# A change to a kernel

A Trainium2 kernel in raw Bass. Each change is traced through the code before it is run; then its result is given, and at the end why.

## The inputs

From the reference program:

~~~python
D_MODEL = 2048
BATCH = 1
SEQ = 256
DEPTH = 1
MLA_HEADS = 8
MLA_Q_RANK = 512
MLA_KV_RANK = 256
MLA_NOPE_DIM = 128
MLA_ROPE_DIM = 64
MLA_QK_DIM = MLA_NOPE_DIM + MLA_ROPE_DIM
MLA_V_DIM = 128
MLA_WIDTH = MLA_HEADS * MLA_V_DIM
ROPE_THETA = 10000.0
Q_BLOCK = 128
NEG_INF = -1e30
GLA_HEADS = 4
GLA_VALUE_DIM = D_MODEL // 2
GLA_KEY_DIM = GLA_VALUE_DIM // 2
GLA_HEAD_K = GLA_KEY_DIM // GLA_HEADS
GLA_HEAD_V = GLA_VALUE_DIM // GLA_HEADS
GLA_GATE_RANK = 16
GLA_GATE_TAU = 16.0
GLA_CHUNK = 64
MIX_WIDTH = MLA_WIDTH + GLA_VALUE_DIM
IN_SPLITS = (MLA_Q_RANK, MLA_KV_RANK, MLA_ROPE_DIM,
             GLA_KEY_DIM, GLA_KEY_DIM, GLA_VALUE_DIM, GLA_GATE_RANK, GLA_VALUE_DIM)
IN_COLS = sum(IN_SPLITS)
D_FF = -(-8 * D_MODEL // (3 * 256)) * 256
N_MOD = 6
RMS_EPS = 1e-6
N_MEM = 256
NSA_HEADS = 16
NSA_GROUPS = 4
NSA_HPG = NSA_HEADS // NSA_GROUPS
HEAD_DIM = 64
NSA_WIDTH = NSA_HEADS * HEAD_DIM
KV_WIDTH = NSA_GROUPS * HEAD_DIM
CMP_LEN = 32
CMP_STRIDE = 16
def setup_inputs(seed=0):
    out = dict(first_inputs(seed))
    for name, value in second_inputs(seed + 1).items():
        if name != "x":
            out[name + "_2"] = value
    return out
def setup_inputs(seed=0):
    import zlib
    import numpy as np
    out = dict(_drawn_inputs(seed))
    spreads = {}
    factors = {'g_pre_mix': 2.747,
     'g_post_mix': 4.431,
     'g_q': 8.0,
     'g_kv': 7.691,
     'g_gla': 15.135,
     'g_pre_ffn': 4.171,
     'g_post_ffn': 18.768,
     'rel_bias_2': 2.868,
     'ln_mix_pre_2': 4.563,
     'ln_mix_post_2': 4.875,
     'ln_x_pre_2': 5.249,
     'ln_x_post_2': 14.878,
     'ln_mem_2': 3.442,
     'ln_ffn_pre_2': 3.566,
     'ln_ffn_post_2': 17.056,
     'cmp_pe_2': 24.174,
     'pool_scale_2': 5.413}
    for name, (base, spread) in spreads.items():
        noise = np.random.default_rng([zlib.crc32(name.encode()), seed]).standard_normal(out[name].shape)
        drawn = base * np.exp(spread * noise) if base else spread * noise
        out[name] = __import__('jax').numpy.asarray(drawn.astype(out[name].dtype))
    for name, factor in factors.items():
        out[name] = (out[name] * factor).astype(out[name].dtype)
    return out
~~~

## The kernel

This version passes the check below. Parts that the changes do not touch are left out, as marked.

~~~python
from contextlib import ExitStack, contextmanager
import numpy as np
import concourse.bass as bass
from concourse import mybir
F32 = mybir.dt.float32
F32R = mybir.dt.float32r
I32 = mybir.dt.int32
U32 = mybir.dt.uint32
ACT = mybir.ActivationFunctionType
ALU = mybir.AluOpType
AX = mybir.AxisListType
P = 128
SEQ, D, RB = 256, 2048, 2
KT = D // P
# ... lines 15 to 28 left out
ZW = Z_RG + GVAL
ZC, ZN = ZW // 8, 8
NH, NG, HD = 16, 4, 64
HPG = NH // NG
KVW = NG * HD
CL, CS, CHID = 32, 16, 128
# ... lines 35 to 52 left out
C_ID, C_TRI, C_BLK, C_ONE, C_FLIP, C_MASK, C_INVF = 0, 128, 256, 384, 512, 640, 1024
# ... lines 54 to 80 left out
class Slabs:
# ... lines 82 to 86 left out
    def loop(self, i, count, praw, plin):
        assert praw % 4 == 0 and plin % 2 == 0
        r, n = self.raw, self.lin
        self.i, self.praw, self.plin = i, praw, plin
        yield
        assert self.raw == r + praw and self.lin == n + plin, (self.raw - r, self.lin - n)
        self.i = None
        self.raw += praw * (count - 1)
        self.lin += plin * (count - 1)
    def plus(self, value, per):
        return value if self.i is None else self.i * per + value
    def raws(self, ahead=0):
        return self.plus(self.raw + ahead, self.praw)
# ... lines 100 to 103 left out
    def next(self, linear=True):
        self.raw += 1
        self.lin += linear
class Chain:
    def __init__(self, eng, sem):
        self.eng, self.sem, self.n = eng, sem, 0
    def __call__(self, ins):
        self.n += 1
        ins.then_inc(self.sem, 1)
# ... lines 113 to 115 left out
TURN_N = {name: n for name, n, _ in TURNS}
TURN0 = {name: sum(m[1] for m in TURNS[:k]) for k, (name, _, _) in enumerate(TURNS)}
GAIN0 = {name: sum(m[1] for m in TURNS[:k] if m[2] == 1) for k, (name, _, _) in enumerate(TURNS)}
HI0 = {name: sum(m[1] * (2 if m[2] == 2 else 1) for m in TURNS[:k]) for k, (name, _, _) in enumerate(TURNS)}
GAINED = {name for name, _, kind in TURNS if kind == 1}
# ... lines 121 to 123 left out
CHUNKS = [("xkv", 2), ("zin", ZN), ("uq", 3), ("uv", 2), ("wout", 4), ("zin2", 2 * Z2N), ("mix", 4), ("xq", 1), ("xo", 4)]
CHUNK0 = {name: sum(n for _, n in CHUNKS[:k]) for k, (name, _) in enumerate(CHUNKS)}
def build(nc, A, out):
    ctx = ExitStack()
    with ctx:
        named = {}
        def S(name):
            if name not in named:
                named[name] = ctx.enter_context(nc.semaphore(name))
            return named[name]
        base = [-(-nc.sbuf_base // 64) * 64]
        def sb(name, shape, dt=F32):
            t = nc.alloc_sbuf_tensor_at(name, shape, dt, offset=base[0])
            base[0] += -(-4 * int(np.prod(shape[1:])) // 32) * 32
            return t
        def at(name, shape, offset, dt=F32):
            return nc.alloc_sbuf_tensor_at(name, shape, dt, offset=offset)
        raw = sb("raw", [P, 4, 2048])
        wh = sb("wh", [P, 2, 2048], F32R)
        wl = sb("wl", [P, 2, 2048], F32R)
        X = sb("X", [P, RB, D])
        xt0 = base[0]
        XTh = sb("XTh", [P, KT, SEQ], F32R)
        xt1 = base[0]
        XTl = sb("XTl", [P, KT, SEQ], F32R)
        xkT = sb("xkT", [P, XH, SEQ])
        xv = sb("xv", [P, RB, XH * XD])
        zb = base[0]
        ZB = sb("ZB", [P, RB * Z2W])
        misc = base[0]
        MISC = sb("MISC", [P, 5120])
        CON = sb("CON", [P, CONST_W])
        vT = sb("vT", [P, P])
        bT = sb("bT", [P, P])
        modA = sb("modA", [P, 4, KT])
        gT = sb("gT", [P, KT])
        cT = sb("cT", [P, KT])
        nstat = sb("nstat", [P, len(NORMS), 3, RB])
        psq = sb("psq", [P, len(POST), RB, 4])
# ... lines 163 to 169 stand in the diff
        posi = sb("posi", [P, RB], I32)
        posf = sb("posf", [P, RB])
        assert base[0] <= nc.sbuf_usable_end, (base[0], nc.sbuf_usable_end)
        Z = at("Z", [P, RB, ZW], zb)
        Z2 = at("Z2", [P, RB, Z2W], zb)
        ROWB = at("ROWB", [P, RB, D], zb)
        MEM = at("MEM", [P, RB, D], zb + 4 * 4096)
        HROW = at("HROW", [P, RB, 512], zb + 4 * 4096)
        SIL = at("SIL", [P, RB, 512], zb + 4 * 5120)
        JUNK = at("JUNK", [P, D], zb + 4 * 8192)
        TMP = at("TMP", [P, 2, 512], zb + 4 * 10240)
        HTh = at("HTh", [P, 4, SEQ], zb + 4 * 11264, F32R)
        HTl = at("HTl", [P, 4, SEQ], zb + 4 * 12288, F32R)
        ACC = at("ACC", [P, D], zb + 4 * 13408)
# ... lines 184 to 188 left out
        G = at("G", [P, D], misc)
        assert xt1 - xt0 == 4 * 4096 and zb + 4 * 15360 <= misc
        PB = [ctx.enter_context(nc.psum_tensor(f"bank{b}", [P, 512], F32)) for b in range(8)]
# ... lines 192 to 194 left out
        ones = CON[:, C_ONE:C_ONE + P]
# ... lines 196 to 213 left out
        decay = sb("decay", [P, GH, NCH])
        ggla = at("ggla", [P, GV], zb + 4 * 12544)
        gst = sb("gst", [P, 3, GH, RB])
# ... lines 217 to 225 left out
        mst = sb("mst", [P, 4, 3, RB])
# ... lines 227 to 239 left out
        relrow = sb("relrow", [NH, REL_W])
        kcT = sb("kcT", [HD, NG, NCMP])
        vc = sb("vc", [NCMP, NG, HD])
        pcT = sb("pcT", [NCMP, 2, P])
        pc = sb("pc", [P, 4, 16])
        nst = sb("nst", [P, 8, 3, 3])
        nprob = sb("nprob", [P, 2, 512])
# ... lines 247 to 251 left out
        TMPP = at("TMPP", [P, 2, 512], misc + 4 * 1536)
# ... lines 253 to 257 left out
        W = {k: kview(A[k], None) for k in (
            "w_ada", "w_in", "w_uq", "w_uk", "w_uv", "w_out", "w_ffn_gate", "w_ffn_up", "w_ffn_down", "w_in_2",
# ... lines 260 to 263 left out
        slab_done, hi_made, slab_used, chunk_out = S("slab_done"), S("hi_made"), S("slab_used"), S("chunk_out")
        landed = [S(f"slab_landed{k}") for k in range(4)]
        @block.sync
        def _(sp):
            st = Slabs()
            def slab(src, parts, linear=True):
                r = st.raw
                if r >= 4:
                    sp.wait_ge(slab_done, st.raws(-3))
                n = int(np.prod(parts))
                dst = raw[:, r % 4, 0:n]
                if len(parts) == 2:
                    dst = dst.rearrange("p (t n) -> p t n", t=parts[0])
                if len(parts) == 3:
                    dst = dst.rearrange("p (g t n) -> p g t n", g=parts[0], t=parts[1])
                sp.dma_start(dst, src).then_inc(landed[r % 4], 16)
                st.next(linear)
            def ada(v, k):
                slab(W["w_ada"][:, k, v * D:(v + 1) * D], (D,), False)
            def cols(w, s, c0, width):
                slab(W[w][:, 4 * s:4 * s + 4, c0:c0 + width], (4, width))
            def load(name, dst, src, **how):
                sp.dma_start(dst, src, **how).then_inc(S(name), 16)
# ... lines 287 to 301 left out
            for k in range(4):
                ada(0, k)
            for c in range(2):
                for s in range(4):
                    cols("w_xkv_2", s, 512 * c, 512)
                    for k in range(3):
# ... lines 308 to 324 stand in the diff
            slab(W["w_uv"], (2, 1024))
            for k in range(KT):
                ada(4, k)
            for c in range(4):
                for s in range(4):
                    cols("w_out", s, 512 * c, 512)
                    ada(5, 4 * c + s)
            def ffn(gate, up, down):
                def part(w, j):
                    for s in range(4):
                        src = bass.ds(j * 512, 512) if st.i is not None else slice(j * 512, j * 512 + 512)
                        slab(W[w][:, 4 * s:4 * s + 4, src], (4, 512))
                def part_down(j):
                    for n in range(4):
                        src = bass.ds(j * 4, 4) if st.i is not None else slice(j * 4, j * 4 + 4)
                        slab(W[down][:, src, 512 * n:512 * n + 512], (4, 512))
                part(gate, 0)
                part(up, 0)
                with sp.Fori(0, FN - 1) as i, st.loop(i, FN - 1, 12, 12):
# ... lines 344 to 348 left out
            for c0, width in Z2_PARTS:
                with sp.Fori(0, Z2N // 2) as i, st.loop(i, Z2N // 2, 8, 8):
                    for c in range(2):
                        for s in range(4):
                            slab(W["w_in_2"][:, 4 * s:4 * s + 4, bass.ds(i * (2 * width) + (c0 + c * width), width)], (4, width))
            slab(wpool, (4, 2, 256))
            sp.wait_ge(S("x_added"), 4)
            sp.wait_ge(S("rel_out"), 16)
            load("rel_in", REL[:, :, :], bass.AP(rel_d.tensor, P - 1, [[REL_W - 1, P], [P * REL_W, NH], [1, SEQ]]))
# ... lines 358 to 361 left out
            sp.wait_ge(chunk_out, RB * CHUNK0["mix"])
# ... lines 363 to 366 left out
            sp.wait_ge(S("nsa_o"), 3 * NH * RB)
# ... lines 368 to 372 left out
            sp.wait_ge(S("pool_lo"), 2 * PG)
# ... lines 374 to 379 left out
            sp.wait_ge(S("x_added"), 6)
# ... lines 381 to 384 left out
            sp.wait_ge(S("x_added"), 8)
            load("gain_in", G[:, :], A["ln_ffn_post_2"].partition_broadcast(P))
            for r in range(RB):
                sp.wait_ge(S("x_added"), 9 + r)
                load("stored", out.rearrange("(r p) n -> p r n", p=P)[:, r, :], X[:, r, :])
            sp.wait_ge(S("stored"), 16 * RB)
        @block.scalar
        def _(act):
# ... lines 393 to 395 left out
            def hi(width=2048):
                act.wait_ge(landed[st.raw % 4], st.landed())
                if st.lin >= 2:
                    act.wait_ge(slab_used, st.lins(-1))
                act.activation(wh[:, st.lin % 2, 0:width], raw[:, st.raw % 4, 0:width], ACT.Copy).then_inc(hi_made, 1)
                st.next()
            def skip(n=1):
                for _ in range(n):
                    st.next(False)
            def norm_stats(name, src, n, ready=None):
                j = NORMS.index(name)
                for r in range(RB):
                    if ready is not None:
# ... lines 409 to 421 left out
            def post_root(name):
                j = NORMS.index(name)
                act.wait_ge(S("squared"), RB * j + RB)
                f(nstat[:, j, 1, :], nstat[:, j, 0, :], ACT.Sqrt, "rooted", scale=1.0 / D, bias=eps[:, 0:1])
# ... lines 426 to 430 left out
            def turn_hi(name, dst, k0=0, gain=None):
                for b in range(TURN_N[name]):
                    g = TURN0[name] + b
                    if gain is not None:
                        act.wait_ge(S("turned"), g + 1)
                        for k in range(2):
                            kt = 2 * b + k
                            f(dst[:, k0 + kt, :], PB[4 + g % 2][:, SEQ * k:SEQ * k + SEQ], ACT.Copy, "turn_hi",
# ... lines 439 to 446 left out
                    f(dst[:, k0 + 2 * b:k0 + 2 * b + 2, :].rearrange("p t n -> p (t n)"), src, ACT.Copy, "turn_hi")
            def chunk_evac(c, dst, width, scale=1.0, done=None, it=None):
                act.wait_ge(slab_used, done)
                for r in range(RB):
                    act.activation(dst(r), PB[2 * (c % 2) + r][:, 0:width], ACT.Copy, scale=scale).then_inc(chunk_out, 1)
            act.wait_ge(S("vec_out"), 2)
            f(cT[:, :], vT[:, V_C:V_C + 16], ACT.Silu, "c_gated")
            act.wait_ge(S("mem_in"), 16)
            act.wait_ge(S("zeroed"), 2)
            norm_stats("mem", lambda r: MEM[:, r, :], D)
            norm_rows("mem", lambda r: MEM[:, r, :], lambda r: ROWB[:, r, :])
            turn_hi("mem", XTh, gain=vT[:, V_LN_MEM:V_LN_MEM + KT])
            skip(4)
            hi()
            for s in range(4):
                skip(3)
                hi()
# ... lines 464 to 467 left out
            for s in range(3):
                skip(3)
                hi()
            skip(7)
            act.wait_ge(S("x_in"), 16)
            norm_stats("x", lambda r: X[:, r, :], D)
            act.wait_ge(S("turned"), TURN0["x"])
            norm_rows("x", lambda r: X[:, r, :], lambda r: ROWB[:, r, :])
# ... lines 476 to 486 stand in the diff
                    for r in range(RB):
                        act.activation(Z[:, r, bass.ds(i * (4 * ZC) + c * ZC, ZC)],
                                       PB[2 * (c % 2) + r][:, 0:ZC], ACT.Copy).then_inc(chunk_out, 1)
# ... lines 490 to 530 left out
                norm_rows(name, lambda r: Z[:, r, c0:c0 + n], lambda r: Z[:, r, c0:c0 + n], RB)
            turn_hi("cq", XTh, gain=vT[:, V_GQ:V_GQ + 4])
            turn_hi("ckv", XTh, 4, gain=vT[:, V_GKV:V_GKV + 2])
            act.wait_ge(S("angle"), 2 * RB)
# ... lines 535 to 540 stand in the diff
                           512, scale=QKD ** -0.5, done=st.lin - 1)
            for b in range(4):
                if b == 1:
                    hi()
# ... lines 545 to 547 left out
            for c in range(2):
                act.wait_ge(S("v_made"), c + 1) if c == 0 else act.wait_ge(slab_used, st.lins())
                for r in range(RB):
                    act.activation(vrow[:, r, 512 * c:512 * c + 512], PB[2 * ((CHUNK0["uv"] + c) % 2) + r][:, :],
# ... lines 552 to 573 left out
            skip(16)
            hi()
            turn_hi("o", XTh)
            for c in range(4):
                for s in range(4):
                    skip()
                    hi()
                chunk_evac(CHUNK0["wout"] + c, lambda r: ROWB[:, r, 512 * c:512 * c + 512], 512,
                           done=st.lin - 1)
                post_square("o", c, lambda r: act.wait_ge(chunk_out, RB * (CHUNK0["wout"] + c) + r + 1))
            post_root("o")
            def ffn(k, pre, added, more, gain=None):
                norm_stats(pre, lambda r: X[:, r, :], D, added)
# ... lines 587 to 589 left out
                def chunk(j):
                    for _ in range(4):
                        hi()
                    act.wait_ge(slab_used, st.lins(-1))
                    if not isinstance(j, int) or k or j:
                        act.wait_ge(S("h_made"), j * RB + b0)
                    for r in range(RB):
                        act.activation(SIL[:, r, :], PB[r][:, :], ACT.Silu).then_inc(S("silu_out"), 1)
                    for _ in range(3):
                        hi()
# ... lines 600 to 604 left out
                chunk(0)
                hi()
                hidden_hi(0)
                with act.Fori(0, FN - 1) as i, st.loop(i, FN - 1, 12, 12):
                    chunk(i + 1)
                    for _ in range(5):
                        hi()
                    hidden_hi(i + 1)
                y_all = 8 * (FN + 1) * (k + 1)
                for n in range(4):
                    if n < 3 or more:
                        hi()
# ... lines 617 to 623 left out
            norm_stats("z2", lambda r: X[:, r, :], D, 2)
            norm_rows("z2", lambda r: X[:, r, :], lambda r: ROWB[:, r, :])
            turn_hi("z2", XTh, gain=vT[:, V_LN_MIX:V_LN_MIX + KT])
            for c0, width in Z2_PARTS:
                with act.Fori(0, Z2N // 2) as i, st.loop(i, Z2N // 2, 8, 8):
                    for c in range(2):
                        for s in range(3):
                            hi(4 * width)
                        hi()
                        act.wait_ge(slab_used, st.lins(-1))
                        for r in range(RB):
                            act.activation(Z2[:, r, bass.ds(i * (2 * width) + (c0 + c * width), width)],
                                           PB[2 * (c % 2) + r][:, 0:width], ACT.Copy).then_inc(chunk_out, 1)
# ... lines 637 to 674 left out
            hi()
# ... lines 676 to 679 left out
            for c in range(4):
                for s in range(4):
                    hi()
            turn_hi("y", XTh)
            for c in range(4):
                for s in range(4):
                    hi()
                chunk_evac(CHUNK0["mix"] + c, lambda r: ROWB[:, r, 512 * c:512 * c + 512], 512,
                           done=st.lin - 1)
                post_square("mix", c, lambda r: act.wait_ge(chunk_out, RB * (CHUNK0["mix"] + c) + r + 1))
            post_root("mix")
            norm_stats("xq", lambda r: X[:, r, :], D, 4)
            norm_rows("xq", lambda r: X[:, r, :], lambda r: ROWB[:, r, :])
            turn_hi("xq", XTh, gain=vT[:, V_LN_X:V_LN_X + KT])
            for s in range(4):
                hi()
            chunk_evac(CHUNK0["xq"], lambda r: HROW[:, r, :], 512, scale=XD ** -0.5, done=st.lin - 1)
# ... lines 697 to 714 left out
            for c in range(4):
                hi()
                chunk_evac(CHUNK0["xo"] + c, lambda r: ROWB[:, r, 512 * c:512 * c + 512], 512,
                           done=st.lin - 1)
                post_square("xo", c, lambda r: act.wait_ge(chunk_out, RB * (CHUNK0["xo"] + c) + r + 1))
            post_root("xo")
            ffn(1, "f2", 6, False, vT[:, V_LN_FFN:V_LN_FFN + KT])
        @block.tensor
        def _(pe):
# ... lines 724 to 737 left out
            def slab_mm(banks, kts, width, first, last, lhs=None):
                hi_t, lo_t = lhs or (XTh, XTl)
                pe.wait_ge(slab_done, st.raws(1))
                n = len(kts)
                w = [t[:, st.lin % 2, 0:n * width].rearrange("p (t n) -> p t n", t=n) for t in (wh, wl)]
                for r in range(RB):
                    for q, k in enumerate(kts):
                        rows = slice(P * r, P * r + P)
                        out_ = PB[banks[r]][:, 0:width]
                        pe.matmul(out_, hi_t[:, k, rows], w[0][:, q, :], start=first and q == 0, stop=False)
                        pe.matmul(out_, hi_t[:, k, rows], w[1][:, q, :], start=False, stop=False)
# ... lines 749 to 755 stand in the diff
                    pe.wait_ge(chunk_out, RB * (c - 1))
# ... lines 757 to 763 stand in the diff
                pe.wait_ge(slab_done, st.raws())
                if v:
                    pe.wait_ge(S("mod_ready"), v)
                for k in range(KT):
                    mm = pe.matmul(PB[7][:, k:k + 1], ACC[:, P * k:P * k + P], ones[:, 0:1], start=True, stop=True)
                mm.then_inc(S("mod_sum"), 1)
            def gain_rows(banks):
                for b in range(4):
                    if b >= 2:
                        pe.wait_ge(S("g_out"), gain_rows.n + b - 1)
                    for k in range(4):
                        mm = pe.matmul(PB[banks[b % 2]][:, P * k:P * k + P],
                                       gT[:, 4 * b + k:4 * b + k + 1].broadcast_to([P, P]), ident, start=True, stop=True)
# ... lines 777 to 785 left out
            pe.wait_ge(S("rel_turned_out"), 1)
            pe.matmul(PB[3][0:NH, 0:SEQ], rbT[:, :], onehot[:, :], start=True, stop=True).then_inc(S("rel_made"), 1)
            turn("mem", lambda r, k: ROWB[:, r, P * k:P * k + P], lambda: pe.wait_ge(S("normed"), RB))
            turned_ready("mem")
# ... lines 790 to 796 stand in the diff
                for k in range(2):
                    for r in range(RB):
                        h = 2 * b + k
                        mm = pe.transpose(PB[4 + b][:, SEQ * k + P * r:SEQ * k + P * r + P], HROW[:, r, XD * h:XD * h + XD],
                                          ident)
# ... lines 802 to 822 stand in the diff
                mm = pe.transpose(PB[6][0:GR, P * r:P * r + P], Z[:, r, Z_AG:Z_RG], ident)
            mm.then_inc(S("a_turned"), 1)
            pe.wait_ge(S("gla_in"), 48)
            pe.wait_ge(S("a_out"), 1)
            for r in range(RB):
                pe.matmul(PB[r][:, :], aT[:, P * r:P * r + P], wgu[:, :], start=True, stop=False)
                pe.matmul(PB[r][:, :], ones[0:1, :], bgr[:, :], start=False, stop=True).then_inc(S("gate_in"), 1)
# ... lines 830 to 883 left out
            turn("cq", lambda r, k: Z[:, r, Z_CQ + P * k:Z_CQ + P * k + P], lambda: pe.wait_ge(S("normed"), RB * 3))
            turn("ckv", lambda r, k: Z[:, r, Z_CKV + P * k:Z_CKV + P * k + P], lambda: pe.wait_ge(S("normed"), RB * 4))
            turned_ready("cq")
# ... lines 887 to 892 stand in the diff
            for b in range(4):
                for k in range(2):
                    h = 2 * b + k
                    o = PB[4 + b][:, SEQ * k:SEQ * k + SEQ]
# ... lines 897 to 902 left out
            st.next()
            pe.wait_ge(slab_done, st.raws(1))
            w = [t[:, st.lin % 2, :].rearrange("p (t n) -> p t n", t=2) for t in (wh, wl)]
            for c in range(2):
                n = CHUNK0["uv"] + c
# ... lines 908 to 916 left out
            st.next()
# ... lines 918 to 923 left out
            pe.wait_ge(chunk_out, RB * CHUNK0["wout"])
# ... lines 925 to 964 left out
            for _ in range(16):
                st.next(False)
            mod_sum(4)
# ... lines 968 to 974 stand in the diff
                y0 = 8 * (FN + 1) * k
                turn(pre, lambda r, q: ROWB[:, r, P * q:P * q + P], lambda: pe.wait_ge(S("normed"), RB * n_normed))
                turned_ready(pre)
                pe.wait_ge(S("y_added"), y0 + 8)
                def gate_up(j):
                    for half in range(2):
# ... lines 981 to 983 left out
                        for s in range(4):
                            slab_mm((2 * half, 2 * half + 1), ALL[4 * s:4 * s + 4], 512, s == 0, s == 3)
# ... lines 986 to 1010 left out
                with pe.Fori(0, FN - 1) as i, st.loop(i, FN - 1, 12, 12):
# ... lines 1012 to 1015 left out
            pe.wait_ge(S("mod_ready"), 6)
# ... lines 1017 to 1020 left out
            for part, (_, width) in enumerate(Z2_PARTS):
                with pe.Fori(0, Z2N // 2) as i, st.loop(i, Z2N // 2, 8, 8):
                    for c in range(2):
                        chunk(c, ALL, width, free=i * 4 + RB * (CHUNK0["zin2"] + Z2N * part + c - 1))
            pe.wait_ge(S("cmp_in"), 64)
            pe.wait_ge(chunk_out, RB * CHUNK0["mix"])
# ... lines 1027 to 1116 left out
            pe.wait_ge(slab_done, st.raws(1))
# ... lines 1118 to 1127 left out
            st.next()
# ... lines 1129 to 1131 left out
            for c in range(4):
                if c >= 2:
                    pe.wait_ge(S("merged"), 3 * RB * (c - 1))
                for half in range(2):
                    for s in range(2):
                        k = 8 * half + 4 * s
                        slab_mm((4 * (c % 2) + 2 * half, 4 * (c % 2) + 2 * half + 1), ALL[k:k + 4], 512, s == 0, s == 1)
            turn("y", lambda r, k: Z2[:, r, P * k:P * k + P], lambda: pe.wait_ge(S("merged"), 3 * RB * 4))
            turned_ready("y")
            for c in range(4):
                chunk(CHUNK0["mix"] + c, ALL, 512)
            turn("xq", lambda r, k: ROWB[:, r, P * k:P * k + P], lambda: pe.wait_ge(S("normed"), RB * 7))
            turned_ready("xq")
            chunk(CHUNK0["xq"], ALL, 512)
            pe.wait_ge(chunk_out, RB * CHUNK0["xo"])
# ... lines 1147 to 1183 left out
            for c in range(4):
                chunk(CHUNK0["xo"] + c, [12, 13, 14, 15], 512)
            ffn(1, "f2", 8)
        @block.vector
        def _(dve):
            st = Slabs()
            link = Chain(dve, S("dve_step"))
            def tt(out_, a, b, op):
                return dve.tensor_tensor(out_, a, b, op)
            def lo(width=2048):
                dve.wait_ge(hi_made, st.lins(1))
# ... lines 1195 to 1206 stand in the diff
                ins.then_inc(slab_done, 1)
                st.next(False)
            def mod_fin(v):
                dve.wait_ge(S("mod_sum"), v + 1)
                if v in (0, 3):
                    tt(modA[:, (0, 0, 0, 2)[v], :], PB[7][:, 0:KT], bT[:, KT * v:KT * v + KT], ALU.add)\
                        .then_inc(S("mod_ready"), 1)
                elif v in (1, 4):
                    gain = vT[:, V_PRE_MIX:V_PRE_MIX + KT] if v == 1 else vT[:, V_PRE_FFN:V_PRE_FFN + KT]
                    link(tt(mtmp[:, :], PB[7][:, 0:KT], bT[:, KT * v:KT * v + KT], ALU.add))
                    dve.scalar_tensor_tensor(modA[:, 1 if v == 1 else 3, :], mtmp[:, :], 1.0, gain, ALU.add, ALU.mult)\
                        .then_inc(S("mod_ready"), 1)
                else:
                    gain = bT[:, 96:112] if v == 2 else bT[:, 112:128]
                    link(tt(mtmp[:, :], PB[7][:, 0:KT], bT[:, KT * v:KT * v + KT], ALU.add))
                    tt(gT[:, :], mtmp[:, :], gain, ALU.mult).then_inc(S("mod_ready"), 1)
# ... lines 1223 to 1226 left out
            def turn_lo(name, hi_t, lo_t, gain=None, shift=None, k0=0):
                n = TURN_N[name]
                def gained(b):
                    g = TURN0[name] + b
                    dve.wait_ge(S("turned"), g + 1)
                    for k in range(2):
                        kt = 2 * b + k
                        half = slice(SEQ * k, SEQ * k + SEQ)
                        ins = dve.tensor_scalar(TMP[:, g % 2, half], PB[4 + g % 2][:, half], gain[:, kt:kt + 1],
                                                shift[:, kt:kt + 1], ALU.mult, ALU.add)
                    ins.then_inc(S("gained"), 1)
                def rest(b):
                    g = TURN0[name] + b
                    dve.wait_ge(S("turn_hi"), HI0[name] + b + 1)
                    src = TMP[:, g % 2, :] if shift is not None else PB[4 + g % 2][:, :]
                    sl = (slice(None), slice(k0 + 2 * b, k0 + 2 * b + 2), slice(None))
                    tt(lo_t[sl].rearrange("p t n -> p (t n)"), src, f32(hi_t[sl].rearrange("p t n -> p (t n)")),
                       ALU.subtract).then_inc(S("turn_free"), 1)
                def gained_rest(b):
                    g = TURN0[name] + b
                    dve.wait_ge(S("turn_hi"), HI0[name] + 2 * b + 2)
                    for k in range(2):
                        kt = 2 * b + k
                        ins = dve.scalar_tensor_tensor(lo_t[:, k0 + kt, :], PB[4 + g % 2][:, SEQ * k:SEQ * k + SEQ],
                                                       gain[:, kt:kt + 1], f32(hi_t[:, k0 + kt, :]), ALU.mult, ALU.subtract)
                    ins.then_inc(S("turn_free"), 1)
                if shift is not None:
# ... lines 1254 to 1258 left out
                else:
                    for b in range(n):
                        rest(b) if gain is None else gained_rest(b)
            def norm_row2(name):
# ... lines 1263 to 1266 left out
                dve.tensor_scalar(ROWB[:, 1, :], src[:, 1, :], nstat[:, j, 2, 1:2], None, ALU.mult).then_inc(S("normed"), 1)
            def weigh(name, c):
                m = 4 * RB * POST.index(name) + RB * c
                for r in range(RB):
                    dve.wait_ge(S("part_sq"), m + r + 1)
                    y = ROWB[:, r, 512 * c:512 * c + 512]
                    tt(y, y, G[:, 512 * c:512 * c + 512], ALU.mult).then_inc(S("weighed"), 1)
            def add_normed(name):
                j, q = NORMS.index(name), POST.index(name)
                dve.wait_ge(S("part_sq"), 4 * RB * (q + 1))
                dve.tensor_reduce(nstat[:, j, 0, :], psq[:, q, :, :], AX.X, ALU.add).then_inc(S("squared"), RB)
# ... lines 1278 to 1281 left out
                for r in range(RB):
                    dve.scalar_tensor_tensor(X[:, r, :], ROWB[:, r, :], nstat[:, j, 2, r:r + 1], X[:, r, :], ALU.mult,
                                             ALU.add).then_inc(S("x_added"), 1)
            dve.memset(eps[:, :], EPS).then_inc(S("zeroed"), 1)
            dve.memset(one[:, :], 1.0).then_inc(S("zeroed"), 1)
            for k in range(2):
                dve.wait_ge(S("vec_turned"), k + 1)
                n = (126, P)[k]
                dve.tensor_copy((vT, bT)[k][:, 0:n], PB[k][:, 0:n]).then_inc(S("vec_out"), 1)
# ... lines 1291 to 1296 left out
            for k in range(4):
                ada(k)
            norm_row2("mem")
            turn_lo("mem", XTh, XTl, gain=vT[:, V_LN_MEM:V_LN_MEM + KT])
            for c in range(2):
                for s in range(4):
                    lo()
                    for k in range(3):
                        ada(3 * s + k + (4 if c == 0 else 0))
                if c == 0:
                    mod_fin(0)
                    dve.wait_ge(S("mod_ready"), 1)
            for k in range(12, KT):
                ada(k)
            dve.wait_ge(S("turned"), TURN0["x"])
            norm_row2("x")
            mod_fin(1)
# ... lines 1314 to 1334 stand in the diff
            link(dve.tensor_copy(posf[:, :], posi[:, :]))
            for r in range(RB):
                for k in range(2):
                    a, t, m = ropes[:, 0, :], ropes[:, 1, :], ropes[:, 2, :]
                    quarter = 0.25 if k == 0 else 0.0
                    link(dve.tensor_scalar(a, invf, posf[:, r:r + 1], None, ALU.mult))
                    link(dve.tensor_scalar(t, a, 1.0 / (2.0 * np.pi), quarter, ALU.mult, ALU.add))
                    link(dve.tensor_scalar(m, t, MAGIC, None, ALU.add))
                    link(dve.tensor_scalar(t, m, -MAGIC, None, ALU.add))
                    for q, part in enumerate(TWO_PI_PARTS):
                        src, dst = ((a, m), (m, a), (a, m))[q]
                        link(dve.scalar_tensor_tensor(dst, t, -part, src, ALU.mult, ALU.add))
                    link(dve.tensor_scalar(a, m, np.pi / 2 if k == 0 else 0.0, None, ALU.add))
# ... lines 1348 to 1357 stand in the diff
                tt(bcs[:, r, :], PB[6 + r][:, :], bcs[:, r, :], ALU.subtract).then_inc(S("left"), 1)
            for r in range(RB):
                q, k = Z[:, r, Z_QG:Z_KG], Z[:, r, Z_KG:Z_VG]
                dve.scalar_tensor_tensor(q, q, GK ** -0.5, eb[:, r, :], ALU.mult, ALU.mult).then_inc(S("decayed"), 1)
                dve.wait_ge(S("edec_out"), r + 1)
# ... lines 1363 to 1368 stand in the diff
                for k in range(2):
                    for r in range(RB):
                        ins = dve.copy_predicated(attT[:, 2 * b + k, r, :], tri.bitcast(U32),
                                                  PB[4 + b][:, SEQ * k + P * r:SEQ * k + P * r + P])
                ins.then_inc(S("att_masked"), 1)
            for m in range(3 * GH):
# ... lines 1375 to 1378 left out
                if n == 0:
                    dve.tensor_copy(states[:, h, 0, :], src).then_inc(S("stated"), 1)
                else:
# ... lines 1382 to 1387 stand in the diff
            for h in range(GH):
                for r in range(RB):
                    v, g = Z_VG + GV * h, Z_RG + GV * h
# ... lines 1391 to 1402 stand in the diff
                kr = Z[:, r, Z_KR:Z_QG].rearrange("p (h d) -> p h d", h=1)
                for x, n in ((qrow[r][:, :, NOPE:QKD], MH), (kr, 1)):
                    cos = cs[:, r, 0:1, :].broadcast_to([P, n, HALF])
# ... lines 1406 to 1408 left out
                    tt(t[0], x1, cos, ALU.mult)
                    tt(t[1], x2, sin, ALU.mult)
                    tt(t[2], x2, cos, ALU.mult)
                    link(tt(t[3], x1, sin, ALU.mult))
                    tt(x1, t[0], t[1], ALU.subtract).then_inc(S("roped_half"), 1)
                    tt(x2, t[2], t[3], ALU.add).then_inc(S("roped"), 1)
                    dve.wait_ge(S("roped"), 2 * r + (n == 1) + 1)
            for t in range(MH + 3):
                if t < MH:
                    ada(2 * t)
                    ada(2 * t + 1)
                h = t - 1
                if 0 <= h < MH:
# ... lines 1422 to 1424 left out
                    tt(prob[:, h % 2, :], PB[6 + h % 2][:, 0:3 * P], mask3, ALU.add).then_inc(S("masked"), 1)
# ... lines 1426 to 1430 left out
                if 0 <= h < MH:
                    dve.wait_ge(S("pv_done"), h + 1)
                    link(dve.reciprocal(mst[:, h % 4, 2, :], mst[:, h % 4, 1, :]))
                    for r in range(RB):
                        dve.tensor_scalar(Z[:, r, Z_QG + VD * h:Z_QG + VD * h + VD], PB[h % 2][:, P * r:P * r + VD],
                                          mst[:, h % 4, 2, r:r + 1], None, ALU.mult).then_inc(S("mla_o"), 1)
            lo()
            mod_fin(4)
            dve.wait_ge(S("mod_ready"), 5)
            turn_lo("o", XTh, XTl)
            for c in range(4):
                for s in range(4):
                    ada(4 * c + s)
                    lo()
                    if c and s == 1:
                        weigh("o", c - 1)
            mod_fin(5)
            add_normed("o")
            def ffn(k, pre, gain, shift, more):
# ... lines 1450 to 1456 left out
                def hidden(j):
                    for r in range(RB):
# ... lines 1459 to 1461 left out
                        tt(HROW[:, r, :], SIL[:, r, :], PB[2 + r][:, :], ALU.mult).then_inc(S("h_made"), 1)
                def hidden_lo(j):
                    for b in range(2):
                        dve.wait_ge(S("hid_hi"), j * 2 + (b0 + b + 1))
                        tt(HTl[:, 2 * b:2 * b + 2, :].rearrange("p t n -> p (t n)"), PB[4 + b][:, :],
                           f32(HTh[:, 2 * b:2 * b + 2, :].rearrange("p t n -> p (t n)")), ALU.subtract)\
                            .then_inc(S("hid_lo"), 1)
                def add(n, j, used):
# ... lines 1470 to 1472 left out
                    for r in range(RB):
                        y = ROWB[:, r, 512 * n:512 * n + 512]
                        tt(y, y, PB[banks[r]][:, :], ALU.add).then_inc(S("y_added"), 1)
                for _ in range(7):
                    lo()
                dve.wait_ge(slab_used, st.lins())
                hidden(0)
                lo()
                hidden_lo(0)
                with dve.Fori(0, FN - 1) as i, st.loop(i, FN - 1, 12, 12):
                    for _ in range(8):
                        lo()
                    dve.wait_ge(slab_used, st.lins(-1))
                    hidden(i + 1)
                    lo()
                    lo()
                    add(0, i, st.lins(-2))
                    lo()
                    add(1, i, st.lins(-2))
                    lo()
                    add(2, i, st.lins(-2))
                    add(3, i, st.lins(-1))
                    hidden_lo(i + 1)
                for n in range(4):
                    if n < 3 or more:
                        lo()
                    last = st.lins(-1) if n < 3 or more else st.lins()
                    add(n, FN - 1, last)
# ... lines 1501 to 1505 left out
            ffn(0, "f1", modA[:, 3, :], modA[:, 2, :], True)
            norm_row2("z2")
            turn_lo("z2", XTh, XTl, gain=vT[:, V_LN_MIX:V_LN_MIX + KT])
            for _, width in Z2_PARTS:
                with dve.Fori(0, Z2N // 2) as i, st.loop(i, Z2N // 2, 8, 8):
                    for c in range(2):
                        for s in range(3):
                            lo(4 * width)
# ... lines 1514 to 1517 left out
            for b in range(4):
# ... lines 1519 to 1524 left out
                for q in range(2):
                    ins = tt(tokens(rawT[HD:2 * HD, k, g + q, 0:SEQ - CS]), tokens(PB[b][HD:2 * HD, SEQ * q + CS:SEQ * q + SEQ]),
                             peT[HD:2 * HD, k:k + 1, :].broadcast_to([HD, n - 1, CS]), ALU.add)
                ins.then_inc(S("raw_out"), 1)
            dve.wait_ge(S("gates_out"), RB)
            dve.wait_ge(S("rel_in"), 16)
            for t in range(NH * RB + 4):
# ... lines 1532 to 1559 left out
                if 0 <= u < NH * RB:
# ... lines 1561 to 1569 left out
                    for c, q in enumerate((1, 2, 0)):
                        src = po[:, HD * c:HD * c + HD]
                        if c == 0:
                            ins = dve.tensor_scalar(o, src, nwt[:, u % 8, q:q + 1], None, ALU.mult)
                        else:
                            ins = dve.scalar_tensor_tensor(o, src, nwt[:, u % 8, q:q + 1], o, ALU.mult, ALU.add)
                        ins.then_inc(S("nsa_o"), 1)
# ... lines 1577 to 1584 left out
            for g in range(PG):
                dve.wait_ge(S("pool_lin"), g + 1) if g < PG - 1 else dve.wait_ge(slab_used, st.lins(-1))
                for q in range(2):
                    k = V_PS + 2 * g + q
                    ins = dve.tensor_scalar(TMPP[:, g % 2, SEQ * q:SEQ * q + SEQ], PB[4 + g][:, SEQ * q:SEQ * q + SEQ],
                                            vT[:, k:k + 1], None, ALU.mult)
                ins.then_inc(S("pool_scaled"), 1)
# ... lines 1592 to 1598 left out
            def merge(c):
                dve.wait_ge(slab_used, before + 4 * (c + 1))
                cols = slice(512 * c, 512 * c + 512)
                for r in range(RB):
                    ga, gp = (Z2[:, r, Z2_M + D * k + 512 * c:Z2_M + D * k + 512 * c + 512] for k in range(2))
                    tt(ga, ga, PB[4 * (c % 2) + r][:, :], ALU.mult).then_inc(S("merged"), 1)
                    tt(gp, gp, PB[4 * (c % 2) + 2 + r][:, :], ALU.mult).then_inc(S("merged"), 1)
                    dve.wait_ge(S("merged"), 6 * c + 3 * r + 2)
                    tt(Z2[:, r, cols], ga, gp, ALU.add).then_inc(S("merged"), 1)
# ... lines 1608 to 1625 left out
            for t in range(XH + 2):
# ... lines 1627 to 1634 left out
                if 0 <= h < XH:
                    dve.wait_ge(S("x_pv"), h + 1)
                    link(dve.reciprocal(mst[:, h % 4, 2, :], mst[:, h % 4, 1, :]))
                    for r in range(RB):
                        dve.tensor_scalar(SIL[:, r, XD * h:XD * h + XD], PB[2 + h % 2][:, P * r:P * r + XD],
                                          mst[:, h % 4, 2, r:r + 1], None, ALU.mult).then_inc(S("xatt_o"), 1)
# ... lines 1641 to 1648 left out
def kernel(**inputs):
# ... lines 1650 to 1659 left out
    host.update(const=const, band=band, onehot=onehot)
    A = {name: nc.dram_tensor(f"in_{name}", a.shape, mybir.dt.from_np(a.dtype), kind="ExternalInput").ap()
# ... lines 1662 to 1666 left out
~~~

## The check

Each version is built for the chip and then run in the instruction-level simulator with its race detector on. The run must end, and the outputs must be finite and agree with the reference within bounds. A version can fail by a data race, a semaphore race, a deadlock, NaN or inf, wrong values, a read of memory that it has not written, or a refusal by the build. The simulator fills memory that was never written with NaN and refuses most reads of bytes that still belong to an earlier tile.

## Change 1, to the kernel above

~~~diff
--- before.py
+++ after.py
@@ -163,7 +163,6 @@
         eps = sb("eps", [P, 1])
         one = sb("one", [P, 1])
         mtmp = sb("mtmp", [P, KT])
-        msum = sb("msum", [P, 2 * KT])
         nwt = sb("nwt", [P, 8, 3])
         ang = sb("ang", [P, RB, 2, HALF])
         cs = sb("cs", [P, RB, 2, HALF])
@@ -308,17 +307,20 @@
                         ada(c, 3 * s + k + (4 if c == 0 else 0))
             for k in range(12, KT):
                 ada(1, k)
-            with sp.Fori(0, 2) as i, st.loop(i, 2, 32, 16):
+            with sp.Fori(0, 2) as i, st.loop(i, 2, 24, 16):
                 for c in range(4):
                     for s in range(4):
                         slab(W["w_in"][:, 4 * s:4 * s + 4, bass.ds(i * (4 * ZC) + c * ZC, ZC)], (4, ZC))
-                        slab(W["w_ada"][:, 4 * c + s, bass.ds(i * D + 2 * D, D)], (D,), False)
+                        if s % 2:
+                            slab(W["w_ada"][:, bass.ds(i * 8 + (2 * c + s // 2), 1), 2 * D:3 * D], (1, D), False)
             cols("w_uq", 0, 0, 512)
             load("gla_in", wgu[:, :], A["w_gate_up"])
             load("gla_in", bgr[:, :], A["b_gate"].rearrange("(a n) -> a n", a=1))
             load("gla_in", ggla[:, :], A["g_gla"].partition_broadcast(P))
             sp.wait_ge(S("rel_row"), 2)
             load("rel_out", rel_d, relrow[:, :].unsqueeze(1).broadcast_to([NH, P, REL_W]))
+            for k in range(KT):
+                ada(3, k)
             for c in (1, 2):
                 cols("w_uq", 0, 512 * c, 512)
             slab(W["w_uk"], (2, 1024))
@@ -476,11 +478,12 @@
             chunk_evac(1, lambda r: xv[:, r, :], 512, done=8)
             turn_hi("x", XTh)
             hi()
-            with act.Fori(0, 2) as i, st.loop(i, 2, 32, 16):
+            with act.Fori(0, 2) as i, st.loop(i, 2, 24, 16):
                 for c in range(4):
-                    for s in range(3):
-                        skip()
-                        hi(4 * ZC)
+                    hi(4 * ZC)
+                    skip()
+                    hi(4 * ZC)
+                    hi(4 * ZC)
                     skip()
                     hi()
                     act.wait_ge(slab_used, st.lins(-1))
@@ -535,6 +538,7 @@
             for r in range(RB):
                 for k in range(2):
                     f(cs[:, r, k, :], ang[:, r, k, :], ACT.Sin, "sines")
+            skip(16)
             for c in range(3):
                 hi()
                 chunk_evac(CHUNK0["uq"] + c, lambda r: qrow[r][:, :, :].rearrange("p h d -> p (h d)")[:, 512 * c:512 * c + 512],
@@ -749,7 +753,7 @@
                         mm = pe.matmul(out_, lo_t[:, k, rows], w[0][:, q, :], start=False, stop=last and q == n - 1)
                 mm.then_inc(slab_used, 1)
                 st.next()
-            def chunk(c, kts, width, skip=0, free=None):
+            def chunk(c, kts, width, skip=(0, 0, 0, 0), free=None):
                 if free is not None:
                     pe.wait_ge(chunk_out, free)
                 elif c >= 2:
@@ -757,7 +761,7 @@
                 n = len(kts) // 4
                 for s in range(n):
                     slab_mm((2 * (c % 2), 2 * (c % 2) + 1), kts[4 * s:4 * s + 4], width, s == 0, s == n - 1)
-                    for _ in range(skip):
+                    for _ in range(skip[s]):
                         st.next(False)
             ALL = list(range(KT))
             def mod_sum(v):
@@ -790,7 +794,7 @@
             pe.wait_ge(S("vec_out"), 2)
             for _ in range(4):
                 st.next(False)
-            chunk(0, ALL, 512, skip=3)
+            chunk(0, ALL, 512, skip=(3, 3, 3, 3))
             mod_sum(0)
             pe.wait_ge(chunk_out, RB)
             for b in range(2):
@@ -802,21 +806,17 @@
                 mm.then_inc(S("xk_turned"), 1)
             pe.wait_ge(S("xk_out"), 2)
             pe.wait_ge(S("rel_row"), 1)
-            chunk(1, ALL, 512, skip=3)
+            chunk(1, ALL, 512, skip=(3, 3, 3, 3))
             for _ in range(4):
                 st.next(False)
             mod_sum(1)
             turn("x", lambda r, k: ROWB[:, r, P * k:P * k + P], lambda: pe.wait_ge(S("normed"), RB * 2))
             turned_ready("x")
-            with pe.Fori(0, 2) as i, st.loop(i, 2, 32, 16):
+            with pe.Fori(0, 2) as i, st.loop(i, 2, 24, 16):
                 for c in range(4):
-                    chunk(c, ALL, ZC, skip=1, free=i * 8 + (RB * (c + 1) if c else RB))
-                pe.wait_ge(slab_done, st.raws())
-                pe.wait_ge(S("mod_ready"), i + 2)
-                for k in range(KT):
-                    mm = pe.matmul(PB[7][:, k:k + 1], ACC[:, P * k:P * k + P], ones[:, 0:1], start=True, stop=True)
-                mm.then_inc(S("mod_sum"), 1)
-            pe.wait_ge(S("gate_ready"), 1)
+                    chunk(c, ALL, ZC, skip=(0, 1, 0, 1), free=i * 8 + (RB * (c + 1) if c else RB))
+            mod_sum(2)
+            pe.wait_ge(S("mod_ready"), 3)
             gain_rows((4, 5))
             pe.wait_ge(chunk_out, RB * CHUNK0["uq"])
             for r in range(RB):
@@ -887,6 +887,10 @@
             pe.wait_ge(S("gla_done"), RB * GH)
             for c in range(3):
                 chunk(CHUNK0["uq"] + c, [0, 1, 2, 3], 512)
+                if c == 0:
+                    for _ in range(KT):
+                        st.next(False)
+                    mod_sum(3)
             turned_ready("ckv")
             pe.wait_ge(slab_done, st.raws(1))
             w = [t[:, st.lin % 2, :].rearrange("p (t n) -> p t n", t=2) for t in (wh, wl)]
@@ -968,7 +972,7 @@
             turn("o", lambda r, k: Z[:, r, Z_QG + P * k:Z_QG + P * k + P], lambda: pe.wait_ge(S("mla_o"), RB * MH))
             turned_ready("o")
             for c in range(4):
-                chunk(CHUNK0["wout"] + c, ALL, 512, skip=1)
+                chunk(CHUNK0["wout"] + c, ALL, 512, skip=(1, 1, 1, 1))
             mod_sum(5)
             def ffn(k, pre, n_normed):
                 b0 = RB * FN * k
@@ -1195,12 +1199,14 @@
                 tt(wl[:, st.lin % 2, 0:width], raw[:, st.raw % 4, 0:width], f32(wh[:, st.lin % 2, 0:width]),
                    ALU.subtract).then_inc(slab_done, 1)
                 st.next()
-            def ada(k):
+            def ada(k, k0=None):
                 dve.wait_ge(landed[st.raw % 4], st.landed())
                 if st.raw or st.i is not None:
                     dve.wait_ge(slab_done, st.raws())
                 w = raw[:, st.raw % 4, :]
-                if k == 0:
+                if k0 is not None:
+                    ins = dve.scalar_tensor_tensor(ACC[:, :], w, cT[:, bass.ds(k0 + k, 1)], ACC[:, :], ALU.mult, ALU.add)
+                elif k == 0:
                     ins = dve.tensor_scalar(ACC[:, :], w, cT[:, 0:1], None, ALU.mult)
                 else:
                     ins = dve.scalar_tensor_tensor(ACC[:, :], w, cT[:, k:k + 1], ACC[:, :], ALU.mult, ALU.add)
@@ -1314,21 +1320,20 @@
             dve.wait_ge(S("mod_ready"), 2)
             turn_lo("x", XTh, XTl, gain=modA[:, 1, :], shift=modA[:, 0, :])
             lo(4 * ZC)
-            with dve.Fori(0, 2) as i, st.loop(i, 2, 32, 16):
+            link(dve.memset(ACC[:, :], 0.0))
+            with dve.Fori(0, 2) as i, st.loop(i, 2, 24, 16):
                 for c in range(4):
-                    for s in range(4):
-                        ada(4 * c + s)
-                        if s < 3:
-                            lo(4 * ZC)
-                        elif c < 3:
-                            lo()
-                lo()
-                dve.wait_ge(S("mod_sum"), i + 3)
-                dve.tensor_copy(msum[:, bass.ds(i * KT, KT)], PB[7][:, 0:KT]).then_inc(S("mod_ready"), 1)
-            dve.wait_ge(S("mod_ready"), 4)
-            link(tt(mtmp[:, :], msum[:, 0:KT], bT[:, 2 * KT:3 * KT], ALU.add))
-            tt(gT[:, :], mtmp[:, :], bT[:, 96:112], ALU.mult).then_inc(S("gate_ready"), 1)
-            tt(modA[:, 2, :], msum[:, KT:2 * KT], bT[:, 3 * KT:4 * KT], ALU.add).then_inc(S("gate_ready"), 1)
+                    lo(4 * ZC)
+                    ada(2 * c, i * 8)
+                    lo(4 * ZC)
+                    lo(4 * ZC)
+                    ada(2 * c + 1, i * 8)
+                    lo()
+            mod_fin(2)
+            shift_f = iter(range(KT))
+            def ada_some(n):
+                for k in (next(shift_f) for _ in range(n)):
+                    ada(k)
             dve.wait_ge(S("a_turned"), 1)
             dve.tensor_copy(aT[:, :], PB[6][0:GR, 0:SEQ]).then_inc(S("a_out"), 1)
             dve.wait_ge(S("pos_in"), 16)
@@ -1348,10 +1353,13 @@
                     dve.tensor_scalar(ang[:, r, k, :], a, 3.1415925, -3.1415925, ALU.min, ALU.max).then_inc(S("angle"), 1)
                     if r + k < 2:
                         dve.wait_ge(S("angle"), 2 * r + k + 1)
+            dve.wait_ge(S("mod_ready"), 3)
+            ada_some(3)
             for r in range(RB):
                 dve.wait_ge(S("log1p"), r + 1)
                 link(dve.scalar_tensor_tensor(la[:, r, :], PB[r][:, :], 0.0, kd[:, r, :], ALU.min, ALU.subtract))
                 dve.tensor_scalar(la[:, r, :], la[:, r, :], 1.0 / 16.0, None, ALU.mult).then_inc(S("log_a"), 1)
+            ada_some(3)
             dve.wait_ge(S("cum"), 2 * RB)
             dve.wait_ge(S("einv_out"), RB)
             for r in range(RB):
@@ -1363,6 +1371,7 @@
                 tt(kd[:, r, :], k, kd[:, r, :], ALU.mult).then_inc(S("k_decayed"), 1)
                 dve.wait_ge(S("k_decayed"), r + 1)
                 tt(k, k, einv[:, r, :], ALU.mult).then_inc(S("decayed"), 1)
+            ada_some(4)
             link(dve.memset(attT[:, :, :, :], 0.0))
             for b in range(2):
                 dve.wait_ge(S("gla_scored"), b + 1)
@@ -1382,6 +1391,7 @@
                     dve.wait_ge(S("stated"), m)
                     dve.scalar_tensor_tensor(states[:, h, n, :], states[:, h, n - 1, :], decay[:, h, n:n + 1], src,
                                              ALU.mult, ALU.add).then_inc(S("stated"), 1)
+            ada_some(5)
             dve.wait_ge(S("gla_root"), 1)
             link(dve.reciprocal(gst[:, 2, :, :], gst[:, 1, :, :]))
             dve.wait_ge(S("r_gated"), RB)
@@ -1391,12 +1401,15 @@
                     link(dve.scalar_tensor_tensor(Z[:, r, v:v + GV], PB[h][:, GV * r:GV * r + GV], gst[:, 2, h, r:r + 1],
                                                   ggla[:, :], ALU.mult, ALU.mult))
                     tt(Z[:, r, v:v + GV], Z[:, r, v:v + GV], Z[:, r, g:g + GV], ALU.mult).then_inc(S("gla_done"), 1)
+            ada_some(1)
             norm_inv("cq")
             norm_inv("ckv")
             turn_lo("cq", XTh, XTl, gain=vT[:, V_GQ:V_GQ + 4])
             turn_lo("ckv", XTh, XTl, gain=vT[:, V_GKV:V_GKV + 2], k0=4)
             for _ in range(4):
                 lo()
+            mod_fin(3)
+            dve.wait_ge(S("mod_ready"), 4)
             dve.wait_ge(S("sines"), 2 * RB)
             dve.wait_ge(chunk_out, RB * CHUNK0["uv"])
             for r in range(RB):
~~~

### Trace

1. The hunks in order.
   - Buffers: `msum` is removed.
   - SP: the zin loop goes from 32 to 24 raw slabs per trip. `w_ada` for v=2 rides in it, and 16 `ada(3, k)` slabs follow `cols("w_uq", 0, 0, 512)`.
   - ACT: the loop skips are reordered, and `skip(16)` is put before the uq chunks.
   - PE: `skip` becomes a tuple. The in-loop sum becomes `mod_sum(2)`, `gate_ready` becomes `mod_ready` 3, and `mod_sum(3)` comes after uq chunk 0.
   - DVE: `ada` takes `k0`, and ACC is zeroed. The loop is reordered, with `mod_fin(2)` after it, `ada_some` 3+3+4+5+1 spread through the GLA phase, and `mod_fin(3)` after four `lo()`.

2. Do the four queues agree on slab order in the loop? SP issues, per c: lin0, lin1, ada, lin2, lin3, ada, which is 6 raw and 4 linear; four c give 24 and 16. ACT took lin0 ahead with `hi()`, then runs hi lin1, skip, hi lin2, hi lin3, skip, hi of the next lin0. DVE took lin0 with `lo(4 * ZC)`, then lo, ada, lo, lo, ada, lo. PE uses `(0, 1, 0, 1)`. All agree, and 24 % 4 == 0 keeps the `landed` slots fixed. At the last c the final `hi()` and `lo()` take uq0 on both engines.

3. Raw counts. Before the loop SP issued 4 + 32 + 4 = 40, and PE counts 4 + 16 + 16 + 4 = 40. After the loop it is 88. `mod_sum(2)` waits `slab_done` at 88, which is the last ada of trip 1, one before the uq0 `lo`. That agrees.

4. Is the v=2 sum right? The slab row is `i * 8 + (2 * c + s // 2)` for s = 1, 3, that is 2c and 2c+1. DVE multiplies by `cT[:, bass.ds(k0 + k, 1)]` with k0 = 8i and k = 2c, 2c+1. Trip 0 covers 0..7 and trip 1 covers 8..15. ACC starts from `link(dve.memset(ACC[:, :], 0.0))`, and `ada` waits `slab_done` for its predecessor. PE's read of ACC for v=1 ended before `mod_fin(1)` passed `mod_sum` 2. The operand is a [P,1] SBUF pointer scalar, a kind the Trainium skill's page "DVE: scalar operands, raw-bit mode, write accounting and state across instructions" allows.

5. `mod_ready`: v=0 gives 1, v=1 gives 2, `mod_fin(2)` gives 3, `mod_fin(3)` gives 4. `mod_fin(2)` writes gT from `bT[:, 96:112]` and PE waits 3 before `gain_rows`. `mod_fin(3)` writes `modA[:, 2, :]`. The later `mod_sum(4)` wait on 4 still works. No other printed line waits on `gate_ready`; the left-out ones cannot be checked.

6. Can the new ada slabs hang? After uq0 the raw is 89, and the 16 adas end at 105. DVE takes 3+3+4+5+1 = 16, the last after its `gla_done` increments. PE waits `gla_done`, uses uq0, steps 16 and waits `slab_done` 105: reachable. ACT's `skip(16)` comes before its next `hi()`, so uq1 is raw 105 on every queue. SP's `slab_done` waits trail by the ring of four, and DVE drains in order. No cycle appears.

7. ACC between phases: `ada(0)` for v=3 overwrites ACC after `dve.wait_ge(S("mod_ready"), 3)`, itself after PE's `mod_sum` 3. That orders PE's read before the write. ACC is now live through GLA at zb + 4*13408. Which GLA buffers overlap those bytes is in left-out lines; printed `ggla` (12544, 256 wide) does not.

8. PB[7] for v=3: PE's `mod_sum(3)` writes `PB[7][:, k:k + 1]` after uq chunk 0. The reader is DVE's `mod_fin(3)`, placed after
   `for _ in range(4): lo()`.
   Those four are uq1, uq2, uk and uv. Who writes PB[7] next? PE runs uq chunks 1 and 2 (numbers 11, 12: banks 2,3 and 0,1), then `turned_ready("ckv")`, then `pe.wait_ge(slab_done, st.raws(1))`, which is the uk slab. Next comes
   `for b in range(4):` ... `o = PB[4 + b][:, SEQ * k:SEQ * k + SEQ]`.
   At b = 3 that is PB[7].

9. Does that wait order DVE's read before b = 3? The uk slab is raw 107, so the wait is for 108, met by the third of the four `lo()`. DVE then still has the uv `lo()` ahead of `mod_fin(3)`. The uv `lo()` needs `hi_made` from ACT, which issues `hi()` for uv only at `if b == 1`, in its loop over the same four blocks. So after uk is ready PE may go through b = 0..3 while DVE still waits for uv.

10. Does another wait close it? `mod_sum(3)` waits only on `slab_done` and `mod_ready` 3, both before its matmuls. `mod_ready` 4 is next needed at `mod_sum(4)`, much later. For v=2 the matching hazard was closed by `pe.wait_ge(S("mod_ready"), 3)`; v=3 has no such line in the printed PE path. The six lines inside the b loop that are left out could hold a wait; none is shown, and in the old program PB[7] had no DVE reader at this point to wait for.

11. Effect: b = 3 covers columns 0..511 of PB[7], including columns 0..15 that `mod_fin(3)` reads. Nothing orders that DVE read before the PE write, so it is an unordered pair on the same bytes. The Trainium skill's page on PSUM also says a TensorE write and a VectorE read on one bank and quadrant at once collide. If the write wins, the FFN shift in `modA[:, 2, :]` is wrong too, but the race comes first.

12. Remaining: `roped` and the MLA scores in `PB[6 + h % 2]` come after `mod_fin(3)` on DVE, so they are no nearer hazard. Removing `msum` frees space, and every printed reader of it goes with it.

13. Weighing: slab order, counts and `mod_ready` values hold. The fault is PB[7], rewritten by the uk block at b = 3 while `mod_fin(3)` has not been ordered before it. ACC's overlap during GLA is a second, unseen risk of the same kind. The forecast is a data race on PB[7], subject to the left-out lines of the uk loop.

Verdict before the run: it fails with a data race (chance of passing: 17 in 100).

### Result

The version failed with a data race.

~~~text
PsumBankConflict: PSUM bank conflict (core 0): DVE READ(bank7) and the earlier PE WRITE(bank7) both use PSUM bank 7, partitions 0-31, and nothing orders them: the earlier instruction is PE instruction #1322 and engine DVE is only synchronized with PE instructions through #1286.
Prior Instruction I-3948 :  PE Matmult out=[dt.float32@bank7_set+256:[[512, 128], [1, 256]]] in=[dt.float32r@XTh_53_set+1280:[[4096, 128], [1, 256]], dt.float32r@wl_51_set+3968:[[4096, 128], [1, 128]]] start_tensor_calc=False stop_tensor_calc=True tile_size=(128, 128) tile_position=(0, 0)  update:S[slab_used]++1
Current Instruction I-9247 : DVE TensorTensor wait:S[mod_sum]>=4 out=[dt.float32@modA_62_set+32:[[64, 128], [1, 16]]] in=[dt.float32@bank7_set:[[512, 128], [1, 16]], dt.float32@bT_61_set+48:[[128, 128], [1, 16]]] op=AluOpType.add  update:S[mod_ready]++1
~~~

## Trying a fix

Steps 8 to 10 found it. PE's `slab_used` Matmult is head 7's last, at b = 3; the DVE TensorTensor waiting `mod_sum` 4 is `mod_fin(3)`. A PE wait before b = 0 would likely deadlock through uv's `hi()`, so the read must move before the uq1 `lo()`.

~~~diff
--- before.py
+++ after.py
@@ -1407,8 +1407,8 @@
             turn_lo("cq", XTh, XTl, gain=vT[:, V_GQ:V_GQ + 4])
             turn_lo("ckv", XTh, XTl, gain=vT[:, V_GKV:V_GKV + 2], k0=4)
+            mod_fin(3)
+            dve.wait_ge(S("mod_ready"), 4)
             for _ in range(4):
                 lo()
-            mod_fin(3)
-            dve.wait_ge(S("mod_ready"), 4)
             dve.wait_ge(S("sines"), 2 * RB)
             dve.wait_ge(chunk_out, RB * CHUNK0["uv"])
~~~

DVE now finishes its bank 7 read and waits `mod_ready` 4 before the uq1 `lo()` raises `slab_done` to 106, which PE needs for uq chunk 1, ahead of b = 3. PE reaches `mod_sum(3)` with uq0 and count 105, so no new cycle appears. Counts, ring slots and space stay the same. What remains is a later fault in left-out lines, such as an overlap with `ACC`; that risk looks small. Chance of passing: 88 in 100.

The patched version passed the check.

The run confirms that bank 7 is now ordered and that no later fault was hidden; the patched version was not run on a chip. It cures the fault. "must move before the uq1 `lo()`" is too strong: before uk's `lo()`, which raises `slab_done` to 108, would do, though untested. Given up is splitting uq1 and uq2 before `mod_sum` 4. The deadlock behind a PE wait before b = 0 was a guess at left-out lines. It does not show that the read had to move: on the printed lines a PE wait for `mod_ready` 4 just before b = 3 would order the pair too, since ACT takes uv's `hi()` already at b = 1. That was not tried, and it also rests on the left-out lines of the b loops.

## Why change 1 failed

A PSUM bank written by one engine and read by another needs an order between the two accesses, as the check's own message requires by bank and partitions, even for different columns.

The passing kernel held PE with `pe.wait_ge(S("gate_ready"), 1)`, after `msum` had copied the bank.

A chip could be harmed (not run). The Trainium skill's PSUM page makes overlapping accesses a collision error, and if the b = 3 write to columns 0 to 15 lands before the read, the FFN shift is wrong.

The trace in hindsight. Steps 8 and 9 decided it. Their counts hold on a recount: uq chunks 11 and 12 in banks 2,3 and 0,1, and `slab_done` 108 for uk. So do those of steps 3 and 6 on which they rest: 40 and 88 raw slabs, and 105 after the adas.

Step 10 left open whether the lines missing from the b loop hold a wait; the message shows that none orders the pair. Step 7's doubt about `ACC` rested on left-out lines. The patched version keeps `ACC` and the spread `ada_some` calls as they are, so the checker found no race there. Step 6's slab order is likewise kept in the patched version.

To carry over. When a PSUM result's evacuation is moved later on the reading engine, find the next matmul into that bank and quadrant and require a wait before it, met by an increment that shows the read complete, such as one on the read itself (one on a trailing nop does not). Check also that the reader does not sit behind work which itself needs that matmul.
